# A change to a kernel

A Trainium2 kernel in raw Bass. Each change is traced through the code before it is run; then its result is given, and at the end why.

## The inputs

From the reference program:

~~~python
D_MODEL = 2048
BATCH = 1
SEQ = 256
DEPTH = 1
HEAD_DIM = 128
N_HEADS = D_MODEL // HEAD_DIM
H_A = N_HEADS // 2
H_B = N_HEADS - H_A
D_A = H_A * HEAD_DIM
D_B = H_B * HEAD_DIM
D_PROJ = 3 * D_A + 3 * D_B + H_B
DILATED_PATTERNS = ((128, 1), (512, 4), (2048, 16))
NUM_BUCKETS = 32
MAX_DISTANCE = 2048
FOX_BLOCK = 128
D_FF = ((8 * D_MODEL // 3 + 127) // 128) * 128
RMS_EPS = 1e-6
NEG_INF = -1e30
ATTN_SCALE = HEAD_DIM ** -0.5
kernel_name = "hybrid_dilated_fox_macaron"
_drawn_inputs = setup_inputs
def setup_inputs(seed: int = 0) -> dict:
    key = jax.random.key(seed)
    ks = jax.random.split(key, 17)
    f32 = jnp.float32
    def gain(k, shape):
        return (1.0 + 0.02 * jax.random.normal(k, shape)).astype(f32)
    x = jax.random.normal(ks[0], (BATCH, SEQ, D_MODEL), f32)
    ffn1_norm = gain(ks[1], (DEPTH, D_MODEL))
    ffn1_w_in = jax.random.normal(ks[2], (DEPTH, D_MODEL, 2 * D_FF), f32) * D_MODEL ** -0.5
    ffn1_w_out = jax.random.normal(ks[3], (DEPTH, D_FF, D_MODEL), f32) * D_FF ** -0.5
    mix_norm = gain(ks[4], (DEPTH, D_MODEL))
    w_in = jax.random.normal(ks[5], (DEPTH, D_MODEL, D_PROJ), f32) * D_MODEL ** -0.5
    q_norm_a = gain(ks[6], (DEPTH, HEAD_DIM))
    k_norm_a = gain(ks[7], (DEPTH, HEAD_DIM))
    q_norm_b = gain(ks[8], (DEPTH, HEAD_DIM))
    k_norm_b = gain(ks[9], (DEPTH, HEAD_DIM))
    forget_bias = (jnp.linspace(1.0, 4.0, H_B, dtype=f32)[None, :]
                   + 0.1 * jax.random.normal(ks[10], (DEPTH, H_B), f32))
    rel_bias_table = 0.5 * jax.random.normal(ks[11], (NUM_BUCKETS, H_A), f32)
    w_out = jax.random.normal(ks[12], (DEPTH, D_A + D_B, D_MODEL), f32) * (D_A + D_B) ** -0.5
    ffn2_norm = gain(ks[13], (DEPTH, D_MODEL))
    ffn2_w_in = jax.random.normal(ks[14], (DEPTH, D_MODEL, 2 * D_FF), f32) * D_MODEL ** -0.5
    ffn2_w_out = jax.random.normal(ks[15], (DEPTH, D_FF, D_MODEL), f32) * D_FF ** -0.5
    return {"x": x, "ffn1_norm": ffn1_norm, "ffn1_w_in": ffn1_w_in, "ffn1_w_out": ffn1_w_out,
            "mix_norm": mix_norm, "w_in": w_in, "q_norm_a": q_norm_a, "k_norm_a": k_norm_a,
            "q_norm_b": q_norm_b, "k_norm_b": k_norm_b, "forget_bias": forget_bias,
            "rel_bias_table": rel_bias_table, "w_out": w_out, "ffn2_norm": ffn2_norm,
            "ffn2_w_in": ffn2_w_in, "ffn2_w_out": ffn2_w_out}
def setup_inputs(seed=0):
    import zlib
    import numpy as np
    out = dict(_drawn_inputs(seed))
    spreads = {}
    factors = {'ffn1_norm': 6.069,
     'mix_norm': 6.224,
     'q_norm_a': 8.0,
     'k_norm_a': 8.0,
     'q_norm_b': 8.0,
     'k_norm_b': 8.0,
     'ffn2_norm': 7.337}
    for name, (base, spread) in spreads.items():
        noise = np.random.default_rng([zlib.crc32(name.encode()), seed]).standard_normal(out[name].shape)
        drawn = base * np.exp(spread * noise) if base else spread * noise
        out[name] = __import__('jax').numpy.asarray(drawn.astype(out[name].dtype))
    for name, factor in factors.items():
        out[name] = (out[name] * factor).astype(out[name].dtype)
    return out
~~~

## The kernel

This version passes the check below. Parts that the changes do not touch are left out, as marked.

~~~python
import math
from contextlib import ExitStack
import numpy as np
import concourse.bass as bass
from concourse import mybir
P = 128
D_MODEL, SEQ, HEAD_DIM = 2048, 256, 128
D_FF = ((8 * D_MODEL // 3 + 127) // 128) * 128
KT = D_MODEL // P
FT = D_FF // P
TB = SEQ // P
H_A = H_B = 8
# ... lines 13 to 20 left out
W = 512
UNITS = -(-D_FF // W)
UNIT_W = [min(W, D_FF - W * j) for j in range(UNITS)]
IN_HALVES = KT // 2
N_OUT = D_MODEL // W
PASSES = 2
GROUPS = N_HEADS // 4
N_QKV = 3 * GROUPS
RAW_SLOTS, QKV_RAW_SLOTS, SLOTS, ACT_SLOTS = 6, 3, 4, 4
# ... lines 30 to 32 left out
LOAD = {"B11": 0, "B12": 1, "B22": 2, "G0": 3, "B21": 4, "G1": 5, "U0": 6, "U1": 7}
OUT_GROUPS = 3
# ... lines 35 to 47 left out
OUT_LEN = len(OUT_ITEMS[0])
# ... lines 49 to 52 left out
    at = {}
# ... lines 54 to 77 left out
QKV_P = OUT_P[0] + PASSES * ACT_PAIRS
# ... lines 79 to 81 left out
END_P = OUT_P[1] + PASSES * ACT_PAIRS
# ... lines 83 to 89 left out
    for u, end in ((0, QKV_P), (1, END_P)):
# ... lines 91 to 105 left out
def layer(nc, io, out):
    f32, f32r = mybir.dt.float32, mybir.dt.float32r
    ALU, ACT, AX = mybir.AluOpType, mybir.ActivationFunctionType, mybir.AxisListType
    ctx = ExitStack()
    with ctx:
# ... lines 111 to 117 left out
        xs = sb("xs", [P, KT, 2, SEQ], f32r)
        forms_at = place[0]
        sf = sb("sf", [P, 4, 4, 2, P], f32r)
        whi = sb("whi", [P, SLOTS, 2 * W], f32r)
        wlo = sb("wlo", [P, SLOTS, 2 * W], f32r)
        raw_at = place[0]
        raw = sb("raw", [P, RAW_SLOTS, 4 * W])
# ... lines 125 to 132 left out
        gains = sb("gains", [P, 64])
# ... lines 134 to 144 left out
        xt = sb("xt", [P, KT, SEQ])
# ... lines 146 to 169 left out
        mult = sb("mult", [P, 3 * P])
# ... lines 171 to 186 left out
        bank = [ctx.enter_context(nc.psum_tensor(f"bank{i}", [P, W], f32)) for i in range(8)]
        acc = [bank[4:6], bank[6:8]]
        turn_bank, logit_bank, probT_bank, o_bank = bank[0:4]
        out_banks = [bank[4:6], bank[6:8], bank[0:2], bank[2:4]]
# ... lines 191 to 207 left out
        raw_full = [sem(f"raw_full{s}") for s in range(RAW_SLOTS)]
# ... lines 209 to 224 left out
        p_banks = [bank[0:4], bank[4:8]]
        weights_hi, weights_lo, weights_used = sem("weights_hi"), sem("weights_lo"), sem("weights_used")
        x_loaded = [sem(f"x_loaded{c}") for c in range(N_OUT)]
        xt_loaded = [sem(f"xt_loaded{c}") for c in range(N_OUT + 1)]
# ... lines 229 to 233 left out
        x_updated, x_psum, x_hi, x_ready = (sem(n) for n in ("x_updated", "x_psum", "x_hi", "x_ready"))
# ... lines 235 to 237 left out
        ga_hi, ga_ready, gs_summed, gs_hi, gs_ready, out_sums, p1_copied, p_joined = (
# ... lines 239 to 252 left out
        stored, bank_done = sem("stored"), sem("bank_done")
        first_half = [sem(f"first_half{q}") for q in range(2)]
        xt_first, first_tile, first_hi, first_lo = (sem(n) for n in ("xt_first", "first_tile", "first_hi", "first_lo"))
        block = ctx.enter_context(nc.Block())
        @block.sync
        def _(sp):
            def free(n):
                for u in range(2):
                    if IN_P[u] <= n < OUT_P[u]:
# ... lines 262 to 266 left out
                        last = {LOAD["B21"]: B21, LOAD["B12"]: T3, LOAD["B22"]: B22, LOAD["G0"]: G0, LOAD["G1"]: G1, LOAD["U0"]: U0, LOAD["U1"]: U0 + 2}[i]
                        return weights_lo, unit_half(u, j) + last + 2
                    end = (QKV_P, END_P)[u]
                    if OUT_P[u] <= n < end:
                        c = (n - OUT_P[u]) // ACT_PAIRS
                        q = OUT_LOADS[c][(n - OUT_P[u]) % ACT_PAIRS]
                        item = ("form", q // 2, "T4") if q < 2 * OUT_GROUPS else ("plain", min(2 * q + 1, FT - 1))
                        return weights_lo, out_half(u, c, item) + 1
                return weights_lo, QKV + 2 * (n - QKV_P) + 2
            def piece(n, src, tiles, w):
                slot = raw_slot(n)
                before = [m for m in range(n) if raw_slot(m) == slot]
                if before:
                    sem_free, value = free(before[-1])
                    sp.wait_ge(sem_free, value)
                sp.dma_start(raw[:, slot, 0:tiles * w].rearrange("p (k f) -> p k f", k=tiles), src).then_inc(raw_full[slot], 16)
            x_rows = io["x"][0].rearrange("(b p) d -> p b d", p=P)
            x_turned = io["x_turned"].rearrange("(k p) s -> p k s", p=P)
            sp.dma_start(gains[:, 0:3 * KT + 4], io["gains_turned"]).then_inc(gains_loaded, 16)
            for u in range(2):
                w_in = io[f"ffn{u + 1}_w_in"][0].rearrange("(k p) f -> p k f", p=P)
                w_out = io[f"ffn{u + 1}_w_out"][0].rearrange("(t p) d -> p t d", p=P)
                for j in range(UNITS):
                    n, w = IN_P[u] + 8 * j, UNIT_W[j]
                    gate, up = slice(W * j, W * j + w), slice(D_FF + W * j, D_FF + W * j + w)
                    if j == 0:
                        for q in range(4):
                            if u == 0 and q < 2:
                                for i in range(2):
                                    k = 4 * q + 2 * i
                                    if q == 0 and i == 0:
                                        sp.dma_start(xt[:, 0:1, :], x_turned[:, 0:1, :]).then_inc(xt_first, 16)
                                        sp.dma_start(xt[:, 1:2, :], x_turned[:, 1:2, :]).then_inc(xt_loaded[N_OUT], 16)
# ... lines 300 to 307 stand in the diff
                                    sp.dma_start(raw[:, q, 2 * i * w:2 * (i + 1) * w].rearrange("p (k f) -> p k f", k=2),
                                                 w_in[:, k:k + 2, gate]).then_inc((first_half[q], raw_full[q])[i], 16)
                                continue
                            if u == 0:
                                sp.dma_start(xt[:, 4 * q:4 * q + 4, :], x_turned[:, 4 * q:4 * q + 4, :]).then_inc(xt_loaded[q], 16)
                            elif q == 3:
                                sp.wait_ge(logit_ready, N_HEADS)
                            piece(n + q, w_in[:, 4 * q:4 * q + 4, gate], 4, w)
                        for q in range(4):
                            piece(n + 4 + q, w_in[:, 4 * q:4 * q + 4, up], 4, w)
                            if u == 0 and q < 2:
                                for c in (2 * q, 2 * q + 1):
                                    sp.dma_start(x[:, :, c * W:(c + 1) * W], x_rows[:, :, c * W:(c + 1) * W]).then_inc(x_loaded[c], 16)
                    else:
                        piece(n + LOAD["B11"], w_in[:, 8:12, up], 4, w)
                        piece(n + LOAD["B12"], w_in[:, 8:12, gate], 4, w)
                        piece(n + LOAD["B22"], w_in[:, 12:16, gate], 4, w)
                        piece(n + LOAD["G0"], w_in[:, 0:4, gate], 4, w)
                        piece(n + LOAD["B21"], w_in[:, 12:16, up], 4, w)
                        piece(n + LOAD["G1"], w_in[:, 4:8, gate], 4, w)
                        piece(n + LOAD["U0"], w_in[:, 0:4, up], 4, w)
                        piece(n + LOAD["U1"], w_in[:, 4:8, up], 4, w)
                n = OUT_P[u]
                for c in range(PASSES):
                    for q in OUT_LOADS[c]:
                        t, tiles = 2 * q, min(2, FT - 2 * q)
                        piece(n, w_out[:, t:t + tiles, 2 * W * c:2 * W * (c + 1)], tiles, 2 * W)
                        n += 1
                if u == 0:
                    w_mix = io["w_in"][0].rearrange("(k p) f -> p k f", p=P)
# ... lines 338 to 342 left out
                                n += 1
                    w_o = io["w_out"][0].rearrange("(k p) d -> p k d", p=P)
                    for c, i in WO_ORDER[0::2]:
                        piece(n, w_o[:, 2 * i:2 * i + 4, W * c:W * c + W], 4, W)
                        n += 1
            assert n == END_P
# ... lines 349 to 355 stand in the diff
            pool.memset(warm[:], 0.0).then_inc(small_set, 1)
            pool.memset(ident[:], 0.0).then_inc(ident_zero, 1)
# ... lines 358 to 363 stand in the diff
            def x_power(s):
                pool.wait_ge(xms_ready, s + 1)
                pool.tensor_tensor(rstd[:, s, :], xms[:, s, :], neg_half[:, 0:TB], ALU.pow).then_inc(rstd_ready, 1)
            pool.wait_ge(small_set, 2)
            x_power(0)
            pool.wait_ge(vec_ready, 1)
# ... lines 370 to 372 left out
            pool.wait_ge(weights_lo, out_half(0, PASSES - 1, ("form", OUT_GROUPS - 1, "T4")) + 1)
            pool.dma_start(wf[:], io["w_in"][0].rearrange("(k p) f -> p k f", p=P)[:, :, 6 * D_A:6 * D_A + H_B]).then_inc(f_loaded, 16)
            pool.dma_start(f_bias[:], io["forget_bias"].to_broadcast([P, H_B])).then_inc(f_loaded, 16)
            pool.dma_start(mult[:], io["c_mult"]).then_inc(mixer_loaded, 16)
            pool.dma_start(causal[:], io["c_causal"]).then_inc(mixer_loaded, 16)
            pool.dma_start(upper[:], io["c_upper"]).then_inc(mixer_loaded, 16)
            pool.wait_ge(weights_lo, QKV)
            pool.wait_ge(weights_used, out_half(0, PASSES - 1, ("form", OUT_GROUPS - 1, "T4")) + 1)
# ... lines 381 to 398 left out
        def _(pe):
            mm = nc.tensor.matmul
            def half(h, banks, ks, w, stationary, k_total):
                pe.wait_ge(weights_lo, h + 1)
                slot = h % SLOTS
                for i, k in enumerate(ks):
                    hi, lo = whi[:, slot, i * w:(i + 1) * w], wlo[:, slot, i * w:(i + 1) * w]
                    for b in range(TB):
# ... lines 407 to 409 left out
                        last = mm(banks[b][:, 0:w], stationary[:, k, 1, tok], hi, start=False, stop=k == k_total - 1,
                                  skip_group_check=True)
# ... lines 412 to 415 left out
            def x_turn(s, n):
                pe.wait_ge(x_updated, 8 * (s - 1) + 2 * (n + 1))
                if s == 2:
                    pe.wait_ge(x_ready, 16 * s + 4 * n)
                banks = x_turn_banks(s, n)
                for i in range(4):
                    for b in range(TB):
                        last = nc.tensor.transpose(banks[i // 2][:, (i % 2) * SEQ + b * P:(i % 2) * SEQ + (b + 1) * P],
                                                   x[:, b, (4 * n + i) * P:(4 * n + i + 1) * P], ident[:])
                last.then_inc(x_psum, 1)
            def act_turn(u, j):
# ... lines 427 to 430 left out
                for i in range(UNIT_W[j] // P):
                    for b in range(TB):
                        last = nc.tensor.transpose(banks[i // 2][:, (i % 2) * SEQ + b * P:(i % 2) * SEQ + (b + 1) * P],
                                                   gset[:, j % 2, b, i * P:(i + 1) * P], ident[:])
                last.then_inc(act_psum, 1)
            def small_products():
                pe.wait_ge(vec_loaded, 48)
                mm(bank[7][0:H_A, 0:VEC], table[:], one_hot[:], start=True, stop=True).then_inc(vec_psum, 1)
            def form(h, bank_out, stationary, w, start):
                for i in range(2):
                    pe.wait_ge(weights_lo, h + i + 1)
                    slot = (h + i) % SLOTS
                    for k in range(2):
                        hi, lo = whi[:, slot, k * w:(k + 1) * w], wlo[:, slot, k * w:(k + 1) * w]
                        st_hi, st_lo = stationary(2 * i + k, 0), stationary(2 * i + k, 1)
                        mm(bank_out[:, 0:w], st_hi, hi, start=start and i == 0 and k == 0, stop=False, skip_group_check=True)
                        mm(bank_out[:, 0:w], st_hi, lo, start=False, stop=False, skip_group_check=True)
# ... lines 448 to 460 stand in the diff
                        mm(banks[b][:, 0:w], xs[:, k + i, 0, tok], hi, start=starts[b] and k + i == 0, stop=False, skip_group_check=True)
                        mm(banks[b][:, 0:w], xs[:, k + i, 0, tok], lo, start=False, stop=False, skip_group_check=True)
                        last = mm(banks[b][:, 0:w], xs[:, k + i, 1, tok], hi, start=False, stop=k + i == last_k, skip_group_check=True)
                last.then_inc(weights_used, 1)
            def plain_unit(u):
# ... lines 466 to 472 stand in the diff
                        small_products()
                    if u == 1 and hh == 2:
                        x_turn(2, 3)
                for hh in range(IN_HALVES):
                    plain(base + IN_HALVES + hh, 2 * hh, (V, Y), (True, True), w, KT - 1)
            def unit(u, j):
                Y, V, Z, X = unit_banks(j)
                base, w, first = unit_half(u, j), UNIT_W[j], (UNITS - 1) * u + j - 1
                blk0, blk1 = slice(0, P), slice(P, 2 * P)
# ... lines 482 to 489 left out
                form(base + B11, Y, lambda k, t: xs[:, 8 + k, t, blk0], w, True)
# ... lines 491 to 496 left out
                form(base + B21, V, lambda k, t: xs[:, 12 + k, t, blk0], w, True)
# ... lines 498 to 506 left out
            def ffn_out(u):
                for c in range(PASSES):
# ... lines 509 to 515 left out
                    for i, item in enumerate(OUT_ITEMS[c][:ends]):
                        h = OUT[u] + OUT_LEN * c + i
                        slot = h % SLOTS
                        if item[0] == "plain":
# ... lines 520 to 523 left out
                            for b in range(TB):
                                tok = slice(b * P, (b + 1) * P)
                                st_hi, st_lo = aw_hi[:, a, a_in, tok], aw_lo[:, a, a_in, tok]
                                for n, bank_out in enumerate(((C11, C12), (C21, C22))[b]):
                                    hi, lo = whi[:, slot, n * W:(n + 1) * W], wlo[:, slot, n * W:(n + 1) * W]
                                    mm(bank_out[:], st_hi, hi, start=i == 0, stop=False, skip_group_check=True)
                                    mm(bank_out[:], st_hi, lo, start=False, stop=False, skip_group_check=True)
                                    last = mm(bank_out[:], st_lo, hi, start=False, stop=k == FT - 1, skip_group_check=True)
                            last.then_inc(weights_used, 1)
                        else:
# ... lines 534 to 538 left out
                            if g == 0 and c and f in ("T1", "B11", "T3", "T2"):
                                pe.wait_ge(x_updated, 8 * 2 * u + 1 + ("T1", "B11", "T3", "T2").index(f))
                            if f == "B11":
                                pe.wait_ge(ga_ready, 2 * group(u, c, g) + 2)
                            pe.wait_ge(weights_lo, h + 1)
                            bank_out = {"T1": P5, "B11": P1, "T3": P7, "T2": P6, "B21": C11, "B22": C12, "T4": C21}[f]
                            blk0, blk1 = slice(0, P), slice(P, 2 * P)
                            for k in range(2):
                                if f in ("B11", "B21", "T4"):
                                    a, tok = (2 if f == "B11" else 3), (blk1 if f == "T4" else blk0)
                                    st_hi, st_lo = aw_hi[:, a, k, tok], aw_lo[:, a, k, tok]
                                else:
                                    form_s = ("T1", "T2", "T3", "B22").index(f)
                                    st_hi, st_lo = sfo[:, form_s, k, 0, :], sfo[:, form_s, k, 1, :]
                                hi, lo = whi[:, slot, k * W:(k + 1) * W], wlo[:, slot, k * W:(k + 1) * W]
                                own = f in ("T1", "B11", "T3", "T2")
                                mm(bank_out[:], st_hi, hi, start=own and g == 0 and k == 0, stop=False, skip_group_check=True)
                                mm(bank_out[:], st_hi, lo, start=False, stop=False, skip_group_check=True)
                                last = mm(bank_out[:], st_lo, hi, start=False, stop=own and g == OUT_GROUPS - 1 and k == 1,
                                          skip_group_check=True)
                            last.then_inc(weights_used, 1)
                        if c == 0 and i == 2:
                            act_turn(u, UNITS - 1)
                        if c and u == 0 and i in (OUT_LEN - 4, OUT_LEN - 2):
                            pe.wait_ge(p_joined, 8 + 4)
                            x_turn(1, (i - OUT_LEN + 4) // 2)
                if u:
                    pe.wait_ge(aw_ready, act_count(1, 1, FT - 1))
# ... lines 567 to 581 stand in the diff
                if m or r:
                    pe.wait_ge(qkT_ready, 2 * m + r)
                for i in range(2):
                    for b in range(TB):
                        last = nc.tensor.transpose(turn_bank[:, i * SEQ + b * P:i * SEQ + (b + 1) * P],
                                                   qn[:, b, (2 * r + i) * P:(2 * r + i + 1) * P], ident[:])
                last.then_inc(qk_psum, 1)
            def forget_product():
                pe.wait_ge(wf_ready, 1)
                pe.wait_ge(x_ready, 32)
                for k in range(KT):
                    mm(o_bank[0:2 * H_B, 0:SEQ], wfs[:, k].rearrange("p a h -> p (a h)"), xs[:, k, 0, :], start=k == 0, stop=False,
                       skip_group_check=True)
                    last = mm(o_bank[0:H_B, 0:SEQ], wfs[:, k, 0, :], xs[:, k, 1, :], start=False, stop=k == KT - 1,
                              skip_group_check=True)
                last.then_inc(f_psum, 1)
            def forget_turn():
                pe.wait_ge(fT_ready, 1)
                for b in range(TB):
                    last = nc.tensor.transpose(o_bank[:, b * 2 * H_B:(b + 1) * 2 * H_B], fT[:, b * P:(b + 1) * P],
                                               ident[0:2 * H_B, 0:2 * H_B])
                last.then_inc(f_psum, 1)
            def forget_sums():
                pe.wait_ge(nlf_ready, 1)
                pe.wait_ge(mixer_loaded, 5 * 16)
                mm(o_bank[:, 0:H_B], upper[:, 0, 0:P], nlf[:, 0, :], start=True, stop=True, skip_group_check=True)
                mm(o_bank[:, H_B:2 * H_B], upper[:, 0, P:SEQ], nlf[:, 0, :], start=True, stop=False, skip_group_check=True)
                mm(o_bank[:, H_B:2 * H_B], upper[:, 1, P:SEQ], nlf[:, 1, :], start=False, stop=True, skip_group_check=True)
                mm(o_bank[0:H_B, SEQ:2 * SEQ], nlf[:, 0, :], upper[:, 0, :], start=True, stop=False, skip_group_check=True)
                mm(o_bank[0:H_B, SEQ + P:2 * SEQ], nlf[:, 1, :], upper[:, 1, P:SEQ], start=False, stop=True,
                   skip_group_check=True).then_inc(ncum_psum, 1)
            def logits(head):
# ... lines 614 to 618 left out
                mm(logit_bank[:, P:3 * P], qT[:, i, P:2 * P], kT[:, i, :], start=True, stop=True,
                   skip_group_check=True).then_inc(logit_psum, 1)
            def prob_turn(head):
# ... lines 622 to 624 left out
                for c in range(3):
                    last = nc.tensor.transpose(probT_bank[:, c * P:(c + 1) * P], pnorm[:, head % 2, c * P:(c + 1) * P], ident[:])
                last.then_inc(probT_psum, 1)
            def weighted(head):
# ... lines 629 to 637 left out
                mm(o_bank[:, 0:SEQ], vN[:, 0, col:col + P], pT[:, 0:SEQ], start=True, stop=False, skip_group_check=True)
                mm(o_bank[:, P:SEQ], vN[:, 1, col:col + P], pT[:, SEQ:3 * P], start=False, stop=True,
                   skip_group_check=True).then_inc(o_psum, 1)
            def between(t):
# ... lines 642 to 650 left out
                    base = IN_HALVES * (3 * (m // 2) + m % 2 + 1)
                    if t == base + 3:
                        qk_turn(m, 0)
                    if t == base + 5:
                        qk_turn(m, 1)
                for head in range(N_HEADS):
# ... lines 657 to 665 stand in the diff
                    c, hh = t // IN_HALVES, t % IN_HALVES
                    if c == 0:
                        pe.wait_ge(x_ready, 16 + max(4, 2 * hh + 2))
                    half(QKV + t, acc[c % 2], (2 * hh, 2 * hh + 1), W, xs, KT)
                    between(t)
            def out_projection():
                for p, (n, i) in enumerate(WO_ORDER):
                    if n > 1 and i == 0:
                        pe.wait_ge(x_updated, 8 + 2 * (n - 1))
# ... lines 675 to 693 left out
        def _(act_e):
            A = nc.scalar.activation
            def loaded(n):
                act_e.wait_ge(raw_full[raw_slot(n)], RAW_FULL[n])
# ... lines 698 to 705 left out
            def x_split_hi(s, n, part=range(4)):
                if s:
                    act_e.wait_ge(x_psum, 4 * (s - 1) + n + 1)
                else:
                    act_e.wait_ge(xt_loaded[N_OUT if n == 0 and part[0] == 1 else n], 16)
                for i in part:
                    k = 4 * n + i
                    A(xs[:, k, 0, :], x_columns(s, n, i), ACT.Copy,
                      scale=gains[:, 16 * s + k:16 * s + k + 1]).then_inc(x_hi, 1)
# ... lines 715 to 723 left out
            def silu(u, j):
                Y, V, Z, X = unit_banks(j)
# ... lines 726 to 753 left out
            def group_act_hi(u, c, g):
                G = group(u, c, g)
                if g or c:
                    c0, g0 = (c, g - 1) if g else (c - 1, OUT_GROUPS - 1)
                    act_e.wait_ge(weights_used, out_half(u, c0, ("form", g0, "T4")) + 1)
# ... lines 759 to 761 left out
                for i in range(2):
                    A(aw_hi[:, 2 + i, :, :], act[:, 4 * g + 2 * i:4 * g + 2 * i + 2, :], ACT.Copy).then_inc(ga_hi, 1)
            def group_form_hi(u, c, g):
                G = group(u, c, g)
                if g or c:
                    c0, g0 = (c, g - 1) if g else (c - 1, OUT_GROUPS - 1)
                    act_e.wait_ge(weights_used, out_half(u, c0, ("form", g0, "B22")) + 1)
                else:
                    act_e.wait_ge(weights_lo, OUT[u])
                act_e.wait_ge(gs_summed, 4 * G + 4)
                A(sfo[:, :, :, 0, :], gs[c], ACT.Copy).then_inc(gs_hi, 1)
            def copy_p1(u, c):
                act_e.wait_ge(weights_used, out_half(u, c, ("form", OUT_GROUPS - 1, "T2")) + 1)
                act_e.wait_ge(p_joined, 8 * (PASSES * u + c))
                A(p1s[:], p_banks[c][1][:], ACT.Copy).then_inc(p1_copied, 1)
            def store(n, b=None):
                act_e.wait_ge(x_updated, 8 * 2 + (2 * n + 2 if b is None else 4 + 2 * b + n - 1))
                if b is None:
                    act_e.dma_start(out[0].rearrange("(b p) d -> p b d", p=P)[:, :, n * W:(n + 1) * W],
                                    x[:, :, n * W:(n + 1) * W]).then_inc(stored, 16)
                else:
                    act_e.dma_start(out[0, b * P:(b + 1) * P, n * W:(n + 1) * W], x[:, b, n * W:(n + 1) * W]).then_inc(stored, 16)
            def plain_unit(u):
                w2 = 2 * UNIT_W[0]
# ... lines 786 to 799 stand in the diff
                    if u == 0 and i == 2:
                        act_e.wait_ge(first_half[1], 16)
                    else:
                        loaded(n)
                    split(IN[u] + i, piece_half(n, i % 2, w2), w2)
                    if u == 0 and i >= 8 and i < 12:
# ... lines 806 to 808 left out
                    if u == 1 and i == 7:
                        x_split_hi(2, 3)
                    if i == 13:
                        for f in range(4):
                            act_e.wait_ge(s_summed, 4 * u + (1, 3, 3, 4)[f])
                            A(sf[:, f, :, 0, :], s_sum(f), ACT.Copy).then_inc(s_hi, 1)
                    if i == 14:
                        silu(u, 0)
            def unit(u, j):
                Y, V, Z, X = unit_banks(j)
# ... lines 819 to 823 left out
                loaded(n + LOAD["B11"])
                for i in range(2):
                    split(base + B11 + i, piece_half(n + LOAD["B11"], i, w2), w2)
                loaded(n + LOAD["G0"])
# ... lines 828 to 921 left out
            def exps(head):
                act_e.wait_ge(nmax_ready, head + 1)
                q = head % 2
                for b in range(TB):
                    c = slice(b * P, b * P + (b + 1) * P)
                    last = A(prob[:, q, c], prob[:, q, c], ACT.Exp, bias=nmx[:, q, b:b + 1],
# ... lines 928 to 935 left out
            def mixer(t):
# ... lines 937 to 940 left out
                if t == 7:
                    x_squares(1, 2)
                    act_e.wait_ge(f_loaded, 32)
                    A(wfs[:, :, 0, :], wf[:], ACT.Copy).then_inc(wf_hi_ready, 1)
                if t == 8:
                    x_squares(1, 3)
                if t == 11:
                    act_e.wait_ge(f_psum, 1)
                    A(fT[:], o_bank[0:2 * H_B, 0:SEQ], ACT.Copy).then_inc(fT_ready, 1)
# ... lines 950 to 960 left out
                if t == 13:
                    act_e.wait_ge(f_psum, 2)
                    A(f_low[:], o_bank[:, 0:2 * TB * H_B].rearrange("p (b a h) -> p b a h", b=TB, a=2)[:, :, 1, :],
                      ACT.Copy).then_inc(f_copied, 1)
                if t == 14:
                    act_e.wait_ge(f_m_ready, 2)
                    A(f_e[:], f_m[:], ACT.Exp).then_inc(f_exped, 1)
                    act_e.wait_ge(f_exped, 1)
                    A(f_e[:], f_e[:], ACT.Ln, bias=1.0).then_inc(f_logged, 1)
                for head in range(N_HEADS):
# ... lines 971 to 983 stand in the diff
            act_e.wait_ge(gains_loaded, 16)
            plain_unit(0)
            for j in range(1, UNITS):
                unit(0, j)
            ffn_out(0)
            x_split_hi(1, 0)
# ... lines 990 to 992 left out
            for p in range(len(WO_ORDER)):
                mixer_split(IN_HALVES * N_QKV + p)
                mixer(IN_HALVES * N_QKV + p)
                for c in range(3):
                    if p == WO_DONE[c] + 7:
                        x_split_hi(2, c)
                    if p == WO_DONE[c] + 8:
                        x_squares(2, c)
            plain_unit(1)
            for j in range(1, UNITS):
# ... lines 1003 to 1009 stand in the diff
            def split(h, src, n_el):
                dve.wait_ge(weights_hi, h + 1)
                V.tensor_tensor(wlo[:, h % SLOTS, 0:n_el], src, whi[:, h % SLOTS, 0:n_el].bitcast(f32),
                                ALU.subtract).then_inc(weights_lo, 1)
            def mixer_split(t):
                split(QKV + t, piece_half(QKV_P + t // 2, t % 2, 2 * W), 2 * W)
            def x_split_lo(s, n, part=range(4)):
                for i in part:
                    k = 4 * n + i
                    dve.wait_ge(x_hi, 16 * s + 4 * n + 2 * (i // 2) + 2)
                    V.scalar_tensor_tensor(xs[:, k, 1, :], x_columns(s, n, i),
                                           gains[:, 16 * s + k:16 * s + k + 1], xs[:, k, 0, :].bitcast(f32),
                                           ALU.mult, ALU.subtract).then_inc(x_ready, 1)
            def form_inputs(u):
                dve.wait_ge(x_ready, 16 * (2 * u + 1))
                V.tensor_tensor(xg[:], xs[:, KT // 2:KT, 0, :].bitcast(f32), xs[:, KT // 2:KT, 1, :].bitcast(f32),
                                ALU.add).then_inc(xg_ready, 1)
            def form_sums(u):
                dve.wait_ge(xg_ready, u + 1)
                A11, A21, A12, A22 = xg[:, 0:4, 0:P], xg[:, 0:4, P:2 * P], xg[:, 4:8, 0:P], xg[:, 4:8, P:2 * P]
                V.tensor_tensor(A22, A21, A22, ALU.add).then_inc(s_summed, 1)
                dve.wait_ge(s_summed, 4 * u + 1)
                V.tensor_tensor(A21, A11, A21, ALU.subtract).then_inc(s_summed, 1)
                V.tensor_tensor(A11, A22, A11, ALU.subtract).then_inc(s_summed, 1)
                dve.wait_ge(s_summed, 4 * u + 3)
                V.tensor_tensor(A12, A12, A11, ALU.subtract).then_inc(s_summed, 1)
            def form_splits(u):
                for f in range(4):
                    dve.wait_ge(s_hi, 4 * u + f + 1)
                    V.tensor_tensor(sf[:, f, :, 1, :], s_sum(f), sf[:, f, :, 0, :].bitcast(f32), ALU.subtract).then_inc(s_ready, 1)
# ... lines 1040 to 1051 left out
            def swiglu(u, j):
                Y, V_, Z, X = unit_banks(j)
# ... lines 1054 to 1109 left out
            def join(u, c, step):
# ... lines 1111 to 1113 left out
                def onto_x(b, n, src, behind):
                    part = x[:, b, (2 * c + n) * W:(2 * c + n + 1) * W]
# ... lines 1116 to 1135 left out
            def small_values():
# ... lines 1137 to 1141 left out
                V.tensor_tensor(vec[:], bank[7][0:H_A, 0:VEC], vec_mask[:], ALU.add).then_inc(vec_ready, 1)
            def full(n):
                dve.wait_ge(raw_full[raw_slot(n)], RAW_FULL[n])
            def whole(n, w):
                return raw[:, raw_slot(n), 0:4 * w]
            def sum_t1(u, j):
# ... lines 1148 to 1150 left out
                if j > 1:
                    dve.wait_ge(weights_lo, unit_half(u, j - 1) + T4 + 2)
                V.tensor_tensor(tsum[:, 0:4 * w], whole(n + LOAD["B12"], w), whole(n + LOAD["B11"], w),
                                ALU.subtract).then_inc(sums_done, 1)
            def sum_t3(u, j):
# ... lines 1156 to 1158 left out
                V.tensor_tensor(whole(n + LOAD["B12"], w), whole(n + LOAD["B22"], w), whole(n + LOAD["B12"], w),
                                ALU.subtract).then_inc(sums_done, 1)
            def sum_t2(u, j):
                n, w = IN_P[u] + 8 * j, UNIT_W[j]
                dve.wait_ge(sums_done, 4 * ((UNITS - 1) * u + j - 1) + 2)
                dve.wait_ge(weights_lo, unit_half(u, j) + B11 + 2)
                V.tensor_tensor(whole(n + LOAD["B11"], w), whole(n + LOAD["B12"], w), whole(n + LOAD["B11"], w),
                                ALU.add).then_inc(sums_done, 1)
            def sum_t4(u, j):
                n, w = IN_P[u] + 8 * j, UNIT_W[j]
                dve.wait_ge(sums_done, 4 * ((UNITS - 1) * u + j - 1) + 3)
                V.tensor_tensor(tsum[:, 0:4 * w], whole(n + LOAD["B21"], w), whole(n + LOAD["B11"], w),
                                ALU.subtract).then_inc(sums_done, 1)
# ... lines 1172 to 1189 stand in the diff
                    split(IN[u] + i, piece_half(IN_P[u] + i // 2, i % 2, w2), w2)
                    if u == 1 and i == 3:
                        x_update(IN[1], acc[1], 3, 1.0)
                    if u == 1 and i == 7:
                        x_split_lo(2, 3)
# ... lines 1195 to 1205 left out
            def unit(u, j):
                Y, V_, Z, X = unit_banks(j)
# ... lines 1208 to 1247 left out
            def ffn_out(u):
                for c in range(PASSES):
                    t4 = OUT_ITEMS[c].index(("form", OUT_GROUPS - 1, "T4"))
                    for i, item in enumerate(OUT_ITEMS[c]):
# ... lines 1252 to 1270 left out
                        for d, item1 in enumerate(ahead[:4]):
                            if item1[0] == "form" and item1[2] == "T1":
                                c1, g1 = (c if i + 1 + d < OUT_LEN else c + 1), item1[1]
# ... lines 1274 to 1323 left out
            def forget_tiles(pair):
# ... lines 1325 to 1328 left out
                for h in (2 * pair, 2 * pair + 1):
                    for b in range(TB):
                        lo, hi = b * P, b * P + (b + 1) * P
                        last = V.scalar_tensor_tensor(dmat[:, H_A + h, lo:hi], dmat[:, H_A + h, lo:hi],
                                                      ncum[:, b, h:h + 1], causal[:, lo:hi], ALU.subtract, ALU.add)
                    last.then_inc(d_built, 1)
            def softmax_max(head):
# ... lines 1336 to 1343 left out
                for b in range(TB):
                    last = V.reduce_max(mx[:, q, b:b + 1], prob[:, q, b * P:b * P + (b + 1) * P], AX.X)
# ... lines 1346 to 1348 left out
            def softmax_norm(head):
                q = head % 2
                dve.wait_ge(exp_ready, head + 1)
                if head < H_A:
                    for b in range(TB):
                        c = slice(b * P, b * P + (b + 1) * P)
                        last = V.scalar_tensor_tensor(prob[:, q, c], prob[:, q, c], 1.0, mult[:, c], ALU.mult, ALU.mult,
# ... lines 1356 to 1362 left out
                for b in range(TB):
                    c = slice(b * P, b * P + (b + 1) * P)
                    last = V.tensor_scalar(pnorm[:, q, c], prob[:, q, c], rden[:, q, b:b + 1], None, ALU.mult)
# ... lines 1366 to 1369 left out
            def mixer(t):
                if t == 3:
                    x_update(QKV, out_banks[2], 2, 0.5)
                    x_update(QKV, out_banks[3], 3, 0.5)
                if t == 2:
                    x_split_lo(1, 1)
                if t in (5, 6):
                    x_split_lo(1, t - 3)
                if t == 7:
                    dve.wait_ge(wf_hi_ready, 1)
                    V.tensor_tensor(wfs[:, :, 1, :], wf[:], wfs[:, :, 0, :].bitcast(f32), ALU.subtract).then_inc(wf_ready, 1)
# ... lines 1381 to 1390 left out
                if t == 14:
                    dve.wait_ge(f_logged, 1)
                    V.tensor_tensor(nlf[:], f_e[:], f_r[:], ALU.add).then_inc(nlf_ready, 1)
                if t == 16:
                    forget_rows()
                if t in (22, 23, 24, 25):
                    forget_tiles(t - 22)
                for head in range(N_HEADS):
                    at = logit_slot(head)
                    if t == at + 4:
# ... lines 1401 to 1407 stand in the diff
            for j in range(1, UNITS):
                unit(0, j)
            ffn_out(0)
            x_split_lo(1, 0)
            for t in range(IN_HALVES * N_QKV):
                mixer_split(t)
                mixer(t)
            for p in range(len(WO_ORDER)):
                mixer_split(IN_HALVES * N_QKV + p)
                mixer(IN_HALVES * N_QKV + p)
                for c in range(3):
                    if p == WO_DONE[c] + 4:
                        x_update(WO + WO_DONE[c] + 1, acc[c % 2], c, 1.0)
                    if p == WO_DONE[c] + 7:
                        x_split_lo(2, c)
            plain_unit(1)
            for j in range(1, UNITS):
                unit(1, j)
            ffn_out(1)
            dve.wait_ge(p_joined, 8 * PASSES * 2)
            for b in range(TB):
                for n in (2, 3):
# ... lines 1430 to 1435 stand in the diff
    large = exact + (np.log(np.maximum(d, np.float32(1)) / np.float32(exact)) / np.float32(math.log(MAX_DISTANCE / exact))
                     * np.float32(NUM_BUCKETS - exact)).astype(np.int32)
    return np.where(np.arange(SEQ) < exact, np.arange(SEQ), np.minimum(large, NUM_BUCKETS - 1))
def constants():
    dist = np.arange(SEQ)
    count = sum(((dist % d == 0) & (dist <= w)).astype(np.float32) for w, d in PATTERNS)
# ... lines 1442 to 1454 left out
def turned(inputs):
    gains = [inputs[name].reshape(-1, P).T for name in ("ffn1_norm", "mix_norm", "ffn2_norm", "q_norm_a", "k_norm_a", "q_norm_b", "k_norm_b")]
    return {"x_turned": inputs["x"][0].T, "gains_turned": np.concatenate(gains, axis=1)}
def kernel(**inputs):
# ... lines 1459 to 1463 left out
    io = {name: nc.dram_tensor(name, a.shape, mybir.dt.from_np(a.dtype), kind="ExternalInput").ap() for name, a in arrays.items()}
# ... lines 1465 to 1468 left out
~~~

## The check

Each version is built for the chip and then run in the instruction-level simulator with its race detector on. The run must end, and the outputs must be finite and agree with the reference within bounds. A version can fail by a data race, a semaphore race, a deadlock, NaN or inf, wrong values, a read of memory that it has not written, or a refusal by the build. The simulator fills memory that was never written with NaN and refuses most reads of bytes that still belong to an earlier tile.

## Change 1, to the kernel above

~~~diff
--- before.py
+++ after.py
@@ -300,8 +300,6 @@
                                         continue
                                     if q == 0:
                                         sp.dma_start(xt[:, 2:4, :], x_turned[:, 2:4, :]).then_inc(xt_loaded[0], 16)
-                                        sp.dma_start(raw[:, 0, 2 * w:4 * w].rearrange("p (k f) -> p k f", k=2),
-                                                     w_in[:, 2:4, gate]).then_inc(raw_full[0], 16)
                                         continue
                                     if i == 0:
                                         sp.dma_start(xt[:, 4:8, :], x_turned[:, 4:8, :]).then_inc(xt_loaded[1], 16)
@@ -349,7 +347,9 @@
             for c in (2, 3):
                 sp.wait_ge(x_updated, 8 * 2 + 4 + c - 1)
                 sp.dma_start(out[0, 0:P, c * W:(c + 1) * W], x[:, 0, c * W:(c + 1) * W]).then_inc(stored, 16)
-            sp.wait_ge(stored, 6 * 16)
+            sp.wait_ge(x_updated, 8 * 2 + 4 + 4)
+            sp.dma_start(out[0, P:2 * P, 3 * W:7 * W // 2], x[:, 1, 3 * W:7 * W // 2]).then_inc(stored, 16)
+            sp.wait_ge(stored, 7 * 16)
         @block.gpsimd
         def _(pool):
             pool.memset(neg_half[:], -0.5).then_inc(small_set, 1)
@@ -358,6 +358,7 @@
             pool.wait_ge(ident_zero, 1)
             pool.affine_select(out=ident[:], in_=ident[:], compare_op=ALU.not_equal, fill=1.0, base=0,
                                pattern=[[-1, P]], channel_multiplier=1).then_inc(ident_ready, 1)
+            pool.wait_ge(xt_loaded[2], 16)
             pool.dma_start(table[:], io["rel_bias_table"]).then_inc(vec_loaded, 16)
             pool.dma_start(one_hot[:], io["c_one_hot"]).then_inc(vec_loaded, 16)
             pool.dma_start(vec_mask[:], io["c_vec_mask"]).then_inc(vec_loaded, 16)
@@ -448,13 +449,13 @@
                         last = mm(bank_out[:, 0:w], st_lo, hi, start=False, stop=i == 1 and k == 1, skip_group_check=True)
                     last.then_inc(weights_used, 1)
             def plain(h, k, banks, starts, w, last_k):
-                if h:
+                if h > 1:
                     pe.wait_ge(weights_lo, h + 1)
                 slot = h % SLOTS
                 for i in range(2):
-                    if h == 0:
-                        pe.wait_ge((first_lo, weights_lo)[i], 1)
-                        pe.wait_ge(x_ready, i + 1)
+                    if h < 2:
+                        pe.wait_ge((first_lo, weights_lo)[i], h + 1)
+                        pe.wait_ge(x_ready, 2 * h + i + 1)
                     hi, lo = whi[:, slot, i * w:(i + 1) * w], wlo[:, slot, i * w:(i + 1) * w]
                     for b in range(TB):
                         tok = slice(b * P, (b + 1) * P)
@@ -466,7 +467,7 @@
                 Y, V, Z, X = unit_banks(0)
                 base, w, s = IN[u], UNIT_W[0], 2 * u
                 for hh in range(IN_HALVES):
-                    if u or hh:
+                    if u or hh > 1:
                         pe.wait_ge(x_ready, 16 * s + 2 * hh + 2)
                     plain(base + hh, 2 * hh, (Z, X), (True, True), w, KT - 1)
                     if u == 0 and hh == 7:
@@ -567,15 +568,24 @@
                 for b in range(TB if u else 0):
                     tok = slice(b * P, (b + 1) * P)
                     for n in range(2):
-                        for k in range(FT - 3, FT):
+                        last_bank = b == TB - 1 and n == 1
+                        if last_bank:
+                            pe.wait_ge(p_joined, 8 * (2 * PASSES - 1) + 4)
+                        steps = [(k, 0, W) for k in range(FT - 3, FT)]
+                        if last_bank:
+                            steps = [(FT - 3, 0, W), (FT - 2, 0, W // 2), (FT - 1, 0, W // 2), (FT - 2, W // 2, W), (FT - 1, W // 2, W)]
+                        for k, c0, c1 in steps:
                             h = out_half(1, 1, ("plain", k))
                             slot, (a, a_in) = h % SLOTS, act_slot(1, k)
                             pe.wait_ge(weights_lo, h + 1)
                             st_hi, st_lo = aw_hi[:, a, a_in, tok], aw_lo[:, a, a_in, tok]
-                            hi, lo = whi[:, slot, n * W:(n + 1) * W], wlo[:, slot, n * W:(n + 1) * W]
-                            mm(out_banks[2 + n][b][:], st_hi, hi, start=False, stop=False, skip_group_check=True)
-                            mm(out_banks[2 + n][b][:], st_hi, lo, start=False, stop=False, skip_group_check=True)
-                            last = mm(out_banks[2 + n][b][:], st_lo, hi, start=False, stop=k == FT - 1, skip_group_check=True)
+                            hi, lo = whi[:, slot, n * W + c0:n * W + c1], wlo[:, slot, n * W + c0:n * W + c1]
+                            bank_out = p_banks[1][0][:, 0:W // 2] if c0 else out_banks[2 + n][b][:, c0:c1]
+                            mm(bank_out, st_hi, hi, start=c0 > 0 and k == FT - 2, stop=False, skip_group_check=True)
+                            mm(bank_out, st_hi, lo, start=False, stop=False, skip_group_check=True)
+                            last = mm(bank_out, st_lo, hi, start=False, stop=k == FT - 1, skip_group_check=True)
+                            if last_bank and k == FT - 1 and c0 == 0:
+                                last.then_inc(bank_done, 1)
                         last.then_inc(bank_done, 1)
             def qk_turn(m, r):
                 pe.wait_ge(qn_ready, 2 * (m + 1))
@@ -657,9 +667,9 @@
                     at = logit_slot(head)
                     if t == at:
                         logits(head)
-                    if t == at + 3:
+                    if t == at + 4:
                         prob_turn(head)
-                    if t == at + 4:
+                    if t == at + 6:
                         weighted(head)
             def qkv():
                 for t in range(IN_HALVES * N_QKV):
@@ -786,14 +796,20 @@
                 for i in range(2 * IN_HALVES):
                     n = IN_P[u] + i // 2
                     if u == 0 and i == 0:
+                        act_e.wait_ge(first_tile, 16)
+                        A(whi[:, 0, 0:w2 // 2], raw[:, 0, 0:w2 // 2], ACT.Copy).then_inc(first_hi, 1)
                         act_e.wait_ge(xt_first, 16)
                         A(xs[:, 0, 0, :], xt[:, 0, :], ACT.Copy, scale=gains[:, 0:1]).then_inc(x_hi, 1)
-                        act_e.wait_ge(first_tile, 16)
-                        A(whi[:, 0, 0:w2 // 2], raw[:, 0, 0:w2 // 2], ACT.Copy).then_inc(first_hi, 1)
-                        x_split_hi(0, 0, (1,))
                         act_e.wait_ge(first_half[0], 16)
                         A(whi[:, 0, w2 // 2:w2], raw[:, 0, w2 // 2:w2], ACT.Copy).then_inc(weights_hi, 1)
-                        x_split_hi(0, 0, (2, 3))
+                        x_split_hi(0, 0, (1,))
+                        continue
+                    if u == 0 and i == 1:
+                        x_split_hi(0, 0, (2,))
+                        loaded(n)
+                        A(whi[:, 1, 0:w2 // 2], raw[:, 0, w2:w2 + w2 // 2], ACT.Copy).then_inc(first_hi, 1)
+                        x_split_hi(0, 0, (3,))
+                        A(whi[:, 1, w2 // 2:w2], raw[:, 0, w2 + w2 // 2:2 * w2], ACT.Copy).then_inc(weights_hi, 1)
                         continue
                     if u == 0 and 2 <= i < 8:
                         x_split_hi(0, i // 2, (0, 1) if i % 2 == 0 else (2, 3))
@@ -971,13 +987,15 @@
                     at = logit_slot(head)
                     if t == at + 5:
                         exps(head)
-                    if t == at + 7:
+                    if t == at + 8:
                         copy_probT(head)
-                    if t == at + 8:
+                    if t == at + 10:
                         mix_split_hi(head)
             w0 = UNIT_W[0]
             for i in range(2):
                 act_e.dma_start(raw[:, 0, i * w0:(i + 1) * w0], io["ffn1_w_in"][0, i * P:(i + 1) * P, 0:w0]).then_inc((first_tile, first_half[0])[i], 16)
+            act_e.dma_start(raw[:, 0, 2 * w0:4 * w0].rearrange("p (k f) -> p k f", k=2),
+                            io["ffn1_w_in"][0].rearrange("(k p) f -> p k f", p=P)[:, 2:4, 0:w0]).then_inc(raw_full[0], 16)
             act_e.wait_ge(small_set, 2)
             A(junk[:, 0, 0:1], warm[:], ACT.Square).then_inc(table_warm, 1)
             act_e.wait_ge(table_warm, 1)
@@ -1003,7 +1021,8 @@
                 unit(1, j)
             ffn_out(1)
             store(2, 1)
-            store(3, 1)
+            act_e.wait_ge(x_updated, 8 * 2 + 4 + 5)
+            act_e.dma_start(out[0, P:2 * P, 7 * W // 2:4 * W], x[:, 1, 7 * W // 2:4 * W]).then_inc(stored, 16)
         @block.vector
         def _(dve):
             V = nc.vector
@@ -1172,18 +1191,15 @@
             def plain_unit(u):
                 w2 = 2 * UNIT_W[0]
                 for i in range(2 * IN_HALVES):
-                    if u == 0 and i == 0:
-                        dve.wait_ge(x_hi, 1)
-                        V.scalar_tensor_tensor(xs[:, 0, 1, :], xt[:, 0, :], gains[:, 0:1], xs[:, 0, 0, :].bitcast(f32),
-                                               ALU.mult, ALU.subtract).then_inc(x_ready, 1)
-                        dve.wait_ge(first_hi, 1)
-                        V.tensor_tensor(wlo[:, 0, 0:w2 // 2], raw[:, 0, 0:w2 // 2], whi[:, 0, 0:w2 // 2].bitcast(f32),
-                                        ALU.subtract).then_inc(first_lo, 1)
-                        x_split_lo(0, 0, (1,))
-                        dve.wait_ge(weights_hi, 1)
-                        V.tensor_tensor(wlo[:, 0, w2 // 2:w2], raw[:, 0, w2 // 2:w2], whi[:, 0, w2 // 2:w2].bitcast(f32),
-                                        ALU.subtract).then_inc(weights_lo, 1)
-                        x_split_lo(0, 0, (2, 3))
+                    if u == 0 and i < 2:
+                        for k in (2 * i, 2 * i + 1):
+                            part = slice((k % 2) * (w2 // 2), (k % 2 + 1) * (w2 // 2))
+                            dve.wait_ge((first_hi, weights_hi)[k % 2], i + 1)
+                            V.tensor_tensor(wlo[:, i, part], raw[:, 0, k * (w2 // 2):(k + 1) * (w2 // 2)],
+                                            whi[:, i, part].bitcast(f32), ALU.subtract).then_inc((first_lo, weights_lo)[k % 2], 1)
+                            dve.wait_ge(x_hi, k + 1)
+                            V.scalar_tensor_tensor(xs[:, k, 1, :], xt[:, k, :], gains[:, k:k + 1], xs[:, k, 0, :].bitcast(f32),
+                                                   ALU.mult, ALU.subtract).then_inc(x_ready, 1)
                         continue
                     if u == 0 and 2 <= i < 8:
                         x_split_lo(0, i // 2, (0, 1) if i % 2 == 0 else (2, 3))
@@ -1401,7 +1417,7 @@
                         softmax_max(head)
                     if t == at + 5:
                         softmax_norm(head)
-                    if t == at + 8:
+                    if t == at + 10:
                         mix_split_lo(head)
             dve.wait_ge(gains_loaded, 16)
             plain_unit(0)
@@ -1430,6 +1446,10 @@
                     dve.wait_ge(bank_done, 2 * b + n - 1)
                     V.scalar_tensor_tensor(x[:, b, n * W:(n + 1) * W], out_banks[n][b][:], 0.5, x[:, b, n * W:(n + 1) * W],
                                            ALU.mult, ALU.add).then_inc(x_updated, 1)
+            dve.wait_ge(bank_done, 5)
+            dve.wait_ge(x_updated, 8 * 2 + 4 + 4)
+            end = x[:, 1, 7 * W // 2:4 * W]
+            V.scalar_tensor_tensor(end, p_banks[1][0][:, 0:W // 2], 0.5, end, ALU.mult, ALU.add).then_inc(x_updated, 1)
 def buckets():
     d = np.arange(SEQ, dtype=np.float32)
     exact = NUM_BUCKETS // 2
~~~

### Trace

1. The hunks in order.
   - SP start: the load of `raw[:, 0, 2w:4w]` with `raw_full[0]` is removed.
   - SP end: one store of `x[:, 1, 3W:7W/2]` is added; `stored` becomes 7*16.
   - Pool: a wait on `xt_loaded[2]` before the small loads.
   - PE `plain`/`plain_unit`: halves 0 and 1 wait per k-tile on `first_lo`, `weights_lo`, `x_ready`.
   - PE tail: the last output bank is split; its right half for k = FT-2, FT-1 goes to `p_banks[1][0]` (bank4); `bank_done` reaches 5.
   - PE `between`: `prob_turn` at+4, `weighted` at+6.
   - ACT `plain_unit`: new order for halves 0 and 1.
   - ACT mixer: `copy_probT` at+8, `mix_split_hi` at+10.
   - ACT start: it now issues the moved load.
   - ACT end: a store of `7W/2:4W`.
   - DVE: halves 0 and 1, `mix_split_lo` at+10, one final add.

2. Is the moved load the same data? SP loaded `w_in[:, 2:4, gate]`; ACT loads `[:, 2:4, 0:w0]` of ffn1, and for j=0 `gate` is 0:512. The destination is 2*512:4*512 of slot 0 in both. `raw_full[0]` still gets 16. ACT issues it before any wait, so `loaded(0)` cannot hang on itself. SP's first reload of slot 0 goes through `piece`, which waits on `free(before[-1])`. The printed part of `free` shows `weights_lo` returns, while the first-unit return is left out. Half 1 still ends at `weights_lo` 2, after every read of the slot, so that count keeps its meaning and also orders the two increments of `raw_full[0]`.

3. ACT sequence: `first_tile` 16, then whi slot 0 left, `first_hi` 1; `xt_first`, then xs k=0, `x_hi` 1; `first_half[0]`, then whi slot 0 right, `weights_hi` 1; k=1 waits on `xt_loaded[N_OUT]`, `x_hi` 2. At i=1, part (2,) waits `xt_loaded[0]`, `x_hi` 3; `loaded(n)`; raw 1024:1536 to whi slot 1 left, `first_hi` 2; k=3, `x_hi` 4; raw 1536:2048 to whi slot 1 right, `weights_hi` 2. With w2=1024 the halves tile exactly. The later totals, `x_hi` 4 and `weights_hi` 2, equal the old ones.

4. DVE: k=0 waits `first_hi` 1; k=1 `weights_hi` 1; k=2 `first_hi` 2; k=3 `weights_hi` 2. It reads raw k*512:(k+1)*512, which matches ACT's source. Each k then waits `x_hi` k+1 and raises `x_ready`. Could DVE and ACT wait on each other? ACT waits only on DMAs there, so no.

5. PE: h=0 waits `first_lo` 1, `x_ready` 1, then `weights_lo` 1, `x_ready` 2. h=1 waits `first_lo` 2, `x_ready` 3, then `weights_lo` 2, `x_ready` 4. DVE's increments are ordered k=0..3, so each value names one k. Half 2 onward has `hh > 1` with `x_ready` 2*hh+2, as before. The removed wait for hh=1 was `x_ready` 4, and the i=1 trip now supplies it.

6. Pool's `xt_loaded[2]`: SP reaches q=2 in `if u == 0` and issues xt 8:12 before `piece(2)`. The first tile loads wait for nothing from Pool. PE's `small_products` waits `vec_loaded` 48 at hh=7, which Pool supplies after that DMA. Before this wait Pool has already made `small_set` and `ident_ready`. No cycle.

7. PE tail. For b=0 and for (1,0), `steps` is unchanged. For (1,1) the bank is `out_banks[3][1]`, bank3. Steps: FT-3 over 0:512 in bank3; FT-2 and FT-1 over 0:256 in bank3, `bank_done` 4; FT-2 and FT-1 over weights 256:512 into bank4 0:256, `bank_done` 5. `start` is true only for the first matmul into bank4. The Trainium skill's PSUM page says a first_mm clears only its own bank, so bank3's bits are safe. The two `then_inc` calls land on different matmuls.

8. Is the sum complete? DVE at `bank_done` 4 adds 0.5*bank3 over the full width; its right half holds everything but FT-2 and FT-1. The final add brings 0.5*bank4[0:256] into `x[:, 1, 7W/2:4W]`, which is exactly the rest. The right half of bank3 never sees `stop=True`. The PSUM page allows a synchronised read of a partial sum, and `forget_product` leaves rows H_B:2*H_B in the same state before `fT` reads them. This closes as legal.

9. Is bank4 free? It was a P bank of the last pass, and PE waits `p_joined` 8*3+4 = 28. The steps of `join` are left out, so the last read of `p_banks[1][0]` cannot be placed by line. The u=0 code waits the same position, `p_joined` 8+4, before `x_turn(1, ...)` writes two banks, though `x_turn_banks` is also left out. The choice of bank is consistent with a known release point but not proved. DVE can reach 32 without `bank_done`, as its final loop waits for that count before the first `bank_done`, so no cycle is visible.

10. Bank collision: while PE fills bank4, DVE's final loop reads banks 0 to 3. DVE reads bank4 only after `bank_done` 5. Its add has one PSUM and one SBUF input, which is legal.

11. Stores. `x_updated` runs 21, 22, 23, 24, then 25. SP waits 24 and stores 3W:7W/2, which the last add never touches. ACT waits 8*2+4+5 = 25 and stores 7W/2:4W. The last add itself waits `x_updated` 24, ordering it after its in-place input. Count: the old total of six, minus `store(3, 1)`, plus two halves, is seven. This matches.

12. Mixer order. The ring has 4 slots, so ACT's split at t needs PE's half t-4. `prob_turn` on PE at+4 needs DVE's norm at+5, whose split needs half at+1: met. `copy_probT` at+8 needs half at+4 and then `prob_turn`, next in PE order. `weighted` at+6 needs that copy: met. `mix_split` at+10 needs half at+6 and then `weighted`: met. The offsets moved together.

13. Does the output projection ask for a head too early? PE blocked at step t lets ACT reach only about t+3, so the last head needs its first use at t >= at+7, formerly at+5. `logit_slot` and `WO_ORDER` are left out, so this cannot be settled. The projection's 32 halves follow 96, so a late order for the last heads is plausible but unseen. The same applies to whether at+10 stays within the last t for head 15.

14. Weighing: the start, the counts and the tail arithmetic close. Two unseen points remain: a hang if the last heads lack two steps of slack, and a race on bank4 if the fourth join step does not free it. The riskiest new access is the `start` matmul into bank4, guarded by `pe.wait_ge(p_joined, 8 * (2 * PASSES - 1) + 4)`. No printed line shows a failure, so a pass is the forecast.

Verdict before the run: it passes the check (chance of passing: 77 in 100).

### Result

The version passed the check. It also gave the right result on a Trainium2 chip.

## Why change 1 passed

A near version failed with a data race:

~~~text
PsumBankConflict: PSUM bank conflict (core 0): DVE READ(bank3) and the earlier PE WRITE(bank3) both use PSUM bank 3, partitions 0-31, and nothing orders them: the earlier instruction is PE instruction #7985 and engine DVE is only synchronized with PE instructions through #7982.
Prior Instruction I-10170 :  PE Matmult out=[dt.float32@bank3_set+256:[[512, 128], [1, 256]]] in=[dt.float32r@whi_52_set+3840:[[4096, 128], [1, 256]], dt.float32r@aw_lo_75_set+384:[[2048, 128], [1, 128]]] start_tensor_calc=False stop_tensor_calc=True tile_size=(128, 128) tile_position=(0, 0)  update:S[bank_done]++1
[cut]
~~~

From that version to this one:

~~~diff
--- before.py
+++ after.py
@@ -570,19 +570,21 @@
                     for n in range(2):
                         last_bank = b == TB - 1 and n == 1
-                        for k in range(FT - 3, FT):
+                        if last_bank:
+                            pe.wait_ge(p_joined, 8 * (2 * PASSES - 1) + 4)
+                        steps = [(k, 0, W) for k in range(FT - 3, FT)]
+                        if last_bank:
+                            steps = [(FT - 3, 0, W), (FT - 2, 0, W // 2), (FT - 1, 0, W // 2), (FT - 2, W // 2, W), (FT - 1, W // 2, W)]
+                        for k, c0, c1 in steps:
                             h = out_half(1, 1, ("plain", k))
                             slot, (a, a_in) = h % SLOTS, act_slot(1, k)
                             pe.wait_ge(weights_lo, h + 1)
                             st_hi, st_lo = aw_hi[:, a, a_in, tok], aw_lo[:, a, a_in, tok]
-                            parts = 2 if last_bank and k == FT - 1 else 1
-                            for part in range(parts):
-                                cols = slice(part * (W // parts), (part + 1) * (W // parts))
-                                of_w = slice(n * W + cols.start, n * W + cols.stop)
-                                bank_out = out_banks[2 + n][b][:, cols]
-                                mm(bank_out, st_hi, whi[:, slot, of_w], start=False, stop=False, skip_group_check=True)
-                                mm(bank_out, st_hi, wlo[:, slot, of_w], start=False, stop=False, skip_group_check=True)
-                                last = mm(bank_out, st_lo, whi[:, slot, of_w], start=False, stop=k == FT - 1, skip_group_check=True)
-                                if part < parts - 1:
-                                    last.then_inc(bank_done, 1)
+                            hi, lo = whi[:, slot, n * W + c0:n * W + c1], wlo[:, slot, n * W + c0:n * W + c1]
+                            bank_out = p_banks[1][0][:, 0:W // 2] if c0 else out_banks[2 + n][b][:, c0:c1]
+                            mm(bank_out, st_hi, hi, start=c0 > 0 and k == FT - 2, stop=False, skip_group_check=True)
+                            mm(bank_out, st_hi, lo, start=False, stop=False, skip_group_check=True)
+                            last = mm(bank_out, st_lo, hi, start=False, stop=k == FT - 1, skip_group_check=True)
+                            if last_bank and k == FT - 1 and c0 == 0:
+                                last.then_inc(bank_done, 1)
                         last.then_inc(bank_done, 1)
             def qk_turn(m, r):
@@ -1442,11 +1444,11 @@
             for b in range(TB):
                 for n in (2, 3):
-                    parts = 2 if b == TB - 1 and n == 3 else 1
-                    for part in range(parts):
-                        cols = slice(part * (W // parts), (part + 1) * (W // parts))
-                        of_x = slice(n * W + cols.start, n * W + cols.stop)
-                        dve.wait_ge(bank_done, 2 * b + n - 1 + part)
-                        V.scalar_tensor_tensor(x[:, b, of_x], out_banks[n][b][:, cols], 0.5, x[:, b, of_x],
-                                               ALU.mult, ALU.add).then_inc(x_updated, 1)
+                    dve.wait_ge(bank_done, 2 * b + n - 1)
+                    V.scalar_tensor_tensor(x[:, b, n * W:(n + 1) * W], out_banks[n][b][:], 0.5, x[:, b, n * W:(n + 1) * W],
+                                           ALU.mult, ALU.add).then_inc(x_updated, 1)
+            dve.wait_ge(bank_done, 5)
+            dve.wait_ge(x_updated, 8 * 2 + 4 + 4)
+            end = x[:, 1, 7 * W // 2:4 * W]
+            V.scalar_tensor_tensor(end, p_banks[1][0][:, 0:W // 2], 0.5, end, ALU.mult, ALU.add).then_inc(x_updated, 1)
 def buckets():
     d = np.arange(SEQ, dtype=np.float32)
~~~

The easiest place to break was the split of the last output tile. DVE is meant to add the finished part while PE still multiplies. The PSUM page of the Trainium skill states the rule: two engines must not touch one bank in the same 32-partition quadrant at once, even at disjoint columns.

The near version kept both column halves in bank3. Its left half signalled `bank_done` 4, and DVE then read `out_banks[n][b][:, cols]`. Three matmuls on the right half followed in the same bank. The message fits: the write goes to `bank3_set+256`, and DVE is synchronized through #7982 while the write is #7985, three later. That the read is the left-half add is likely, since the message does not print it.

Here `bank_out = p_banks[1][0][:, 0:W // 2] if c0 else ...` sends the right-half products of FT-2 and FT-1 to bank4. Nothing writes bank3 after `bank_done` 4, so the full-width add is ordered. Bank4 is read only after `dve.wait_ge(bank_done, 5)`. Its first matmul has `start` true, and PE first waits `p_joined` 28. The two adds together give the whole sum. The near version on a chip: not run.

The trace in hindsight. Steps 7 and 10 decided it: bank3 takes its last write before `bank_done` 4, and PE then fills bank4 while DVE reads banks 0 to 3. Steps 9 and 13 rested on left-out lines (`join`, `x_turn_banks`, `logit_slot`, `WO_ORDER`), as did part of step 2 (`free`). The clean run settles them for the simulator: no hang from the later head offsets, no reported race on bank4 or on raw slot 0. The right chip result agrees but does not prove that no race exists.

To carry over. When a PSUM tile is split so that one engine drains a part while PE still accumulates the rest, check that the parts lie in different banks (or quadrants), not merely different columns, and that the new bank is released and started afresh.
